# A change to a kernel

A Trainium2 kernel in raw Bass. Each change is traced through the code before it is run; then its result is given, and at the end why.

## The inputs

From the reference program:

~~~python
D_MODEL = 1024
BATCH = 1
SEQ = 512
DEPTH = 2
GRID_W = 64
CTX_LEN = 256
N_MIXERS = 2
N_GLA_LAYERS = (DEPTH + 1) // 2
N_MLA_LAYERS = DEPTH // 2
EPS = 1e-6
GLA_HEADS = 4
GLA_DK = D_MODEL // 2 // GLA_HEADS
GLA_DV = D_MODEL // GLA_HEADS
GLA_GATE_RANK = 16
GLA_GATE_NORMALIZER = 16.0
GLA_CHUNK = 64
GLA_IN = 2 * GLA_HEADS * GLA_DK + 2 * GLA_HEADS * GLA_DV
MLA_HEADS = 8
MLA_NOPE = 128
MLA_ROPE = 64
MLA_QK = MLA_NOPE + MLA_ROPE
MLA_V = 128
MLA_Q_RANK = 384
MLA_KV_RANK = 256
MLA_DOWN = MLA_Q_RANK + MLA_KV_RANK + MLA_ROPE
ROPE_THETA = 10000.0
ROPE_FREQS = MLA_ROPE // 4
Q_BLOCK = 128
D_FF = 2816
CONV_W = 3
HEAD_DIM = 64
SWA_Q_HEADS = 8
SWA_KV_HEADS = 2
WINDOW = 128
BLOCK = 128
DIFF_HEADS = 4
DIFF_QK_DIM = 64
DIFF_V_DIM = 2 * DIFF_QK_DIM
D_FF_2 = ((8 * D_MODEL // 3 + 127) // 128) * 128
CONV_WIDTH = 3
NEG = -1e30
SWA_Q = SWA_Q_HEADS * HEAD_DIM
SWA_KV = SWA_KV_HEADS * HEAD_DIM
DIFF_Q = DIFF_HEADS * 2 * DIFF_QK_DIM
DIFF_V = DIFF_HEADS * DIFF_V_DIM
def setup_inputs(seed=0):
    out = dict(first_inputs(seed))
    for name, value in second_inputs(seed + 1).items():
        if name != "x":
            out[name + "_2"] = value
    return out
def setup_inputs(seed=0):
    import zlib
    import numpy as np
    out = dict(_drawn_inputs(seed))
    spreads = {}
    factors = {'gla_gate_b': 4.126,
     'gla_out_norm': 4.358,
     'mla_q_lora_norm': 8.0,
     'mla_kv_lora_norm': 3.168,
     'mla_q_norm': 8.0,
     'mla_k_norm': 8.0,
     'ffn_conv_b': 3.029,
     'qn_a_2': 8.0,
     'kn_a_2': 8.0,
     'sink_2': 8.0,
     'qn_b_2': 5.516,
     'kn_b_2': 5.922,
     'lk2_2': 4.175,
     'subln_2': 3.916,
     'g_ffn_2': 3.25,
     'conv_b_2': 4.673}
    for name, (base, spread) in spreads.items():
        noise = np.random.default_rng([zlib.crc32(name.encode()), seed]).standard_normal(out[name].shape)
        drawn = base * np.exp(spread * noise) if base else spread * noise
        out[name] = __import__('jax').numpy.asarray(drawn.astype(out[name].dtype))
    for name, factor in factors.items():
        out[name] = (out[name] * factor).astype(out[name].dtype)
    return out
~~~

## The kernel

This version passes the check below. Parts that the changes do not touch are left out, as marked.

~~~python
from contextlib import ExitStack
import numpy as np
import concourse.bass as bass
from concourse import mybir
F32 = mybir.dt.float32
F32R = mybir.dt.float32r
I32 = mybir.dt.int32
ALU = mybir.AluOpType
ACT = mybir.ActivationFunctionType
AX = mybir.AxisListType
P = 128
D = 1024
# ... lines 13 to 15 left out
SEG_X, SEG_C = (0, NX), (NX, NT)
ALL, ONLY_X = (SEG_X, SEG_C), (SEG_X,)
# ... lines 18 to 84 left out
        self.sems, self.n, self.passed = sems, {k: 0 for k in sems}, []
    def at(self, name, lag=0, on=None):
        v = self.n[name] - lag
        return (self.sems[on or name], v) if v > 0 else None
    def next(self, name, by=1):
        self.n[name] += by
        return self.at(name)
# ... lines 92 to 202 left out
def mla_specs(QN0, QR0, MK0, MV0):
# ... lines 204 to 207 left out
    s += [dict(kind="norm", latent="kv", k=2, dmas=1, segs=ALL, half=False, dim=P, gain="kn_nope",
# ... lines 209 to 221 left out
def build(nc, A, out):
    ctx = ExitStack()
    with ctx:
# ... lines 225 to 229 left out
        T = as_loaded.enter_context(nc.sbuf_tensor("temps", [P, 6, NT], F32))
# ... lines 231 to 238 left out
        WL = sb("w_lo", [P, RING], F32R)
# ... lines 240 to 280 left out
        PS = ctx.enter_context(nc.psum_tensor("psum", [P, 8, 512], F32))
# ... lines 282 to 289 left out
        def pieces(segs):
# ... lines 291 to 294 left out
            return ((0, HALF), (HALF, HALF)) if segs is ALL else ((0, NX),)
        def width(segs):
            return NT if segs is ALL else NX
        def lin_at(t, segs, slots, upper=0):
            if segs in (SHIFTED, SHIFTED_X) and slots == 4:
                return raw_tile(ALL if segs is SHIFTED else ONLY_X, t - FFN_T[segs is SHIFTED_X])
            if segs is SHIFTED or segs is SHIFTED_X:
                a = t % slots * 1024 + (128 if segs is SHIFTED else 256)
                return PSF[:, a:a + segs[0][1]]
            if segs is ALL:
                return pair((t + upper + (2 if FFN_T[0] <= t < FFN_T[0] + 60 else 0)) % slots)
            if slots == 4:
                return PS[:, upper + (t - FFN_T[1] + 3) % 4, :]
            return PS[:, (2 * t - upper - FFN_T[1] + 3) % 4, :] if upper else PS[:, 2 * (t % 2), :]
# ... lines 309 to 353 left out
        UP_ROWS = {ALL: raw_rows(lambda k, lo: RAW_WIDE(8 * lo + k), NX, NT, 48, 1),
# ... lines 355 to 361 left out
        def raw_sum(segs):
            return pair(2) if segs is ALL else PS[:, 7, :]
        def raw_tile(segs, j):
            if segs is ALL:
# ... lines 366 to 372 left out
        def up_at(t, segs):
            return lin_at(t, segs, 4, 4 if segs is ONLY_X and t < FFN_T[1] + 60 else 0)
# ... lines 375 to 381 left out
        QA0, KA0, VA0, QB0, KB0, VB0, PT2, E2 = 8192, 10240, 10752, 11264, 13312, 15360, 17408, 19456
        names = """setup_dma x_in0 x_in1 x_in2 x_in3 x_in4 x_in5 x_in6 x_in7 pc_dma w_in0 w_in1 w_in2 w_in3 w_in4 w_in5 ada_in0 ada_in1 ada_in2 ada_in3 ada_in4 ada_in5 ada_in6 ada_in7 rows_in rows_silu block_in0 block_in1 block_in2 block_in3 late_in0 late_in1 out_dma w2_dma
            vt_in ready act_own dve_own w_hi w_lo lin_done free_a free_v
            tr_done cs_made ada_done ada_turned rows_made mod_made res_sq sq_added sum_done rs_made t_made h_hi h_done
            vt_done z_shared z_done z_taken l_made b_made exps_made ends_made ks_made lk_made qk_made q2_made kt_done kt_made sc_done mt_made
            state_done upd o_done o_taken sq_made on_made ot_done ot_taken gated u_made silu_made prod_made act_hi act_ready
            tail_sum tail_rs tail_made rot_in0 rot_in1 kpe_in rope_made down_taken key_taken v_done v_even v_odd up_taken lat_sq lat_sum kpe_squared cn_done kpe_made
            pool_own qk_split tail_hi tail_lo nm_made e_made p_made tp_done pt_made pv_done factor_made y_scaled y_hi y_done od_made
            lam_in lam_sum lam_exp sub_rs zero_made raw_hi raw_done raw_scaled dve_gate""".split()
        sems = {n: ctx.enter_context(nc.semaphore(n)) for n in names}
        def conv_col(kind, l, tap, part, half, i):
            if kind == 1:
                return v_("conv_w", l * 132 + tap * 44 + part * FT + half * FH + i)
            return v_("conv_w2", l * 66 + tap * FT + half * FH + i)
        def bias_col(kind, l, part, half, i):
            if kind == 1:
                return v_("conv_b", l * 44 + part * FT + half * FH + i)
            return v_("conv_b2", l * 22 + half * FH + i)
        GLA_ORDER = [[4, 5, 0, 1, 2, 3], [5, 4, 3, 2, 1, 0]]
        def gla_tile(h, j):
            return AF[:, W0 + (h % 2 * 8 + j) * NT:W0 + (h % 2 * 8 + j + 1) * NT]
        def gate_sums(h, d):
            return gla_tile(h, 4 + d) if h else T[:, 4 + d, :]
        def key_gates(h, d):
            return gla_tile(h, 2 + d) if h else T[:, 2 + d, :]
        def log_gate(h, d):
            if h == 0:
                return key_gates(0, d)
            if h == 1:
                return (ADA_IN[:, 0:NT], SQSUM[:, :])[d]
            return f_(QK0 + (h - 2 + 4 * d) * NT, NT)
        def keys(h, d):
            return key_gates(h, d)
        def queries(h, d):
            return gla_tile(h, d) if h else gate_sums(h, d)
        def decay(h, kind):
            return DEC[:, h % 2, kind * 2 * NCH:(kind + 1) * 2 * NCH].rearrange("p (d c) -> p d c", d=2)
        def tile_decay(h):
            return DEC[:, h % 2, 6 * NCH:7 * NCH].rearrange("p (d t) -> p d t", d=2)
        def gla_value_bank(u, r):
            return PS[:, ((4, 5, 6, 7, 2, 3), (0, 1, 4, 5, 6, 7))[u][r], :]
        def r_tile(h, v):
            return R0 + (2 * h + v) * NT
        def y_tile(h, v):
            return QK0 + (h + 4 * v) * NT
        def ffn_sum(t):
            return pair((t + (2 if t == FFN_T[0] else 0)) % 4)
        def work(d):
            return PSF[:, 2560 + d * NT:2560 + (d + 1) * NT]
        def turned(h, v):
            return PSF[:, v * NT:(v + 1) * NT] if h == GH - 1 else work(v)
        def normed_piece(t):
            return T[:, 4 + t // 3, t % 3 * 256:t % 3 * 256 + 256]
        def mixed(h):
            return AF[:, W0 + (h % 2 * 8 + 6) * NT:W0 + (h % 2 * 8 + 8) * NT].rearrange("p (a n) -> p a n", a=2)[:, :, NT // 2:NT]
        GATED = [T[:, 2, :], ADA_IN[:, 0:NT]]
        STATE = [T[:, 3, 0:512], SQSUM[:, 0:512]]
        LATENTS = ((3, NX, LC0, 384, CNQ0), (2, NT, LC0 + 3 * NX, 256, CN0), (1, NT, LC0 + 3 * NX + 2 * NT, 64, None))
        E1 = [T[:, 2 + n, :] for n in range(4)]
        KV_ROOT, KPE_ROOT, KPE_SQ = (f_(a, NT) for a in (6144, 9216, 8448))
        KV_BUFS = [X[:, 3 * t:3 * t + 3, NX:NT] for t in range(2)]
        def thirds(ap):
            return ap.rearrange("p (a b) -> p a b", a=3)
        ROOTS_AHEAD, GLA_SCORES = 4, 3 * GH
        DOWN_RS = X[:, 0:3, NX:NT]
        FIRST_KEY, LAST_KEY = 12, 19
        def key_buffer(n):
            return (T[:, 2, :], T[:, 3, :], SQSUM[:, :])[n % 3]
        def value_bank(i):
            return PS[:, (2, 3, 0, 1)[i % 4], :]
        def value_ready(i):
            return (sems["lin_done"], V_T + 1 + i // 6) if i % 6 == 5 else (sems["v_done"], i + int(i < 5))
        def value_rows(i):
            return f_(MV0 + i % 6 * D + i // 6 * NX, NX)
        def down_latent(m):
            return f_(LC0 + (m * NX if m < 3 else 3 * NX + (m - 3) * NT), NX if m < 3 else NT)
        def down_shift(m):
            return ST[:, 48 + 2 * m:50 + 2 * m]
        MLA_ROPES, ROPES, ROPE_LAG = 5, 13, 4
        MLA_TAILS = 20
        KPE_TURNED = f_(8448, NX)
        ROTATED = [ADA_IN[:, 0:NX], ADA_IN[:, NX:2 * NX]]
        KPE_HIGH = XR[:, 0:3, NX:NT]
        def key_high(h):
            return high_r((6144, 8192)[h // 2 % 2] + h % 2 * NT, NT)
        def query_high(h):
            return high_r((2048, 3072)[h // 2 % 2] + h % 2 * NX, NX)
        def rope_high(g):
            return high_r((7680, 9728)[g % 2], NX)
        PT1 = [AF[:, PT0 + i * NT:PT0 + (i + 1) * NT] for i in range(4)]
        PTB = AF[:, PT2:PT2 + 2048].rearrange("p (t q) -> p t q", q=NX)
        BAND = 9
        def band_bank(n):
            return 4 + 2 * (n % 2)
        def square_high(n):
            return TR[:, 2 * (n % 2):2 * (n % 2) + 2, NX:NT]
        def square_low(n):
            return TR[:, n % 2, 0:NX]
        SCALED_AFTER = 12
        NORMED = X[:, 2:4, NX:NT]
        FACTOR = [f_(E2 + q * 1024 + NX, NX) for q in (0, 3)]
        def one_over_sums(q):
            return f_(E2 + (1 + q // 2) * 1024 + 6 * P + q % 2 * P, P)
        def band_step(n):
            return 2 * (n - BAND) if BAND <= n < 18 else None
        def window(q):
            return max(0, q - 1), min(3, q + 1) - max(0, q - 1) + 1
        block = ctx.enter_context(nc.Block())
        const, weights = A["const"], A["weights"]
        NFIX = [C_FIX + i * PC for i in range(4)]
        @block.sync
        def _(sp):
            C = Counts(sems)
            def load(t):
                if FREED[t] > 0:
                    sp.wait_ge(sems["lin_done"], FREED[t])
                src = weights[START[t]:START[t + 1]].rearrange("(p n) -> p n", p=P)
                sp.dma_start(raw(t), src).then_inc(*C.out(f"w_in{t % N_IN}", 16))
            sp.dma_start(VT[:, :], A["vectors"]).then_inc(*C.out("vt_in", 16))
            xt = A["xt"].rearrange("p (k n) -> p k n", n=NT)
            for k in range(DT):
                sp.dma_start(X[:, k, :], xt[:, k, :]).then_inc(*C.out(f"x_in{k}", 16))
            def load_ada(k):
                sp.dma_start(ada_weights(k), A["ada_first"][k]).then_inc(*C.out(f"ada_in{k}", 16))
            def load_block(b):
                if b >= 4:
                    sp.wait_ge(sems["mod_made"], FIRST + b - 3)
                sp.dma_start(ada_block(b), A["ada"][b]).then_inc(*C.out(f"block_in{b % 4}", 16))
            load_ada(0)
            load(0)
            load_ada(1)
            load(1)
            load(2)
# ... lines 515 to 557 left out
            pool.wait_ge(sems["lin_done"], FFN_T[0] + 2)
# ... lines 559 to 577 left out
                    pool.wait_ge(sems["lin_done"], V_T + 2)
# ... lines 579 to 599 left out
        def _(pe):
# ... lines 601 to 604 left out
            def linear(n, segs, hi, lo, free, slots, ready=None, between=None, upper=0, inside=None, freed=None):
                tiles = range(C.n["lin_done"], C.n["lin_done"] + n)
                for t in tiles:
                    if inside is None:
                        pe.wait_ge(sems["w_lo"], t + 1)
                    wait(pe, C.at(free, lag=slots - 1) if freed is None else freed or None)
                    C.n[free] += 1
                n_k = ROWS[tiles[0]]
                for k in range(n_k):
# ... lines 614 to 616 left out
                    for t in tiles:
                        if inside is not None and k == 0:
                            pe.wait_ge(sems["w_lo"], t + 1)
                        for a, (w, x) in enumerate(((w_hi(t), hi), (w_hi(t), lo), (w_lo(t), hi))):
                            for s, m in pieces(segs):
                                last = mm(lin_at(t, segs, slots, upper)[:, s:s + m], w[:, c], x(k, s, m),
# ... lines 623 to 633 left out
            def norm_sum(segs, at=None):
                dst = at if at is not None else ffn_sum(C.n["lin_done"]) if segs is ALL else PS[:, 4, :]
# ... lines 636 to 660 left out
            def first_sum():
                for k in (0, 1, 2, 7, 3):
# ... lines 663 to 666 left out
                    for s, n in pieces(ALL):
# ... lines 668 to 679 left out
            linear(3, ALL, hi, lo, "free_a", 4, progress("h_done", 8), inside=ahead_of)
            def values_tile(u, c):
                t = C.n["lin_done"]
                pe.wait_ge(sems["w_lo"], t + 1)
                for r in range(NTT):
                    if c == 0:
                        if u == 0 and r == 4:
                            pe.wait_ge(*C.at("free_a", lag=1))
                        if u == 1 and r == 0:
                            pe.wait_ge(*C.at("free_a"))
# ... lines 690 to 712 left out
            for m in range(2, 24):
# ... lines 714 to 718 left out
                linear(1, ALL, hi, lo, "free_a", 2)
# ... lines 720 to 726 left out
            pe.wait_ge(*C.at("free_a"))
# ... lines 728 to 747 left out
                def at(d, t):
                    return PS[:, d, t * P:(t + 1) * P] if t < 4 else PS[:, 2, d * 256 + (t - 4) * P:d * 256 + (t - 3) * P]
# ... lines 750 to 812 left out
            residual(ALL, lambda k, a, n: r_(y_tile(k // 2, k % 2) + a, n), lambda k, a, n: r_(r_tile(k // 2, k % 2) + a, n),
# ... lines 814 to 816 left out
            def ffn(segs, raw=False):
                nt = width(segs)
                hi, lo = (raw_hi, raw_lo) if raw else (wide_of(0), wide_of(1)) if segs is ALL else (hi_of(nt), lo_of(nt))
# ... lines 820 to 824 left out
                else:
                    shifted, rows = SHIFTED if segs is ALL else SHIFTED_X, UP_ROWS[segs]
# ... lines 827 to 832 left out
                    for n, count in enumerate((0, 1, 2, 3) if segs is ALL else (0, 0, 3, 3)):
                        freed = (sems["up_taken"], base + count) if count else ()
                        linear(1, segs, hi, lo, "free_v", 4, progress("h_done", 8) if n == 0 else None, upper=upper, freed=freed)
                for half in range(2):
                    for m in range((1 if raw else FIRST_RAW + 4) * (half == 0), 2 * FH):
                        linear(1, segs, hi, lo, "free_v", 4, upper=upper)
                    residual(segs, a_hi, a_lo, progress("act_ready", FH))
            ffn(ALL)
            class Tail:
                def __init__(self):
                    self.n = 0
                def stage2(self, spec, behind):
                    par = self.n % 2
                    self.n += 1
                    pe.wait_ge(*C.at("free_a", lag=behind))
                    wait(pe, C.at("tail_sum", lag=1, on="tail_made"))
                    dst = flat(2 + par)
                    if spec["kind"] == "norm":
                        if spec["segs"] is ALL:
                            dst = pair(2 + par)
                        for s, n in pieces(spec["segs"]):
                            last = mm(dst[:, s:s + n], blk if spec["half"] else ones, T[:, par, s:s + n], start=True, stop=True)
                    else:
                        for t in range(width(spec["segs"]) // P):
                            last = pe.transpose(dst[:, t * P:(t + 1) * P], T[:, par, t * P:(t + 1) * P], ident)
                    last.then_inc(*C.out("tail_sum"))
            def pipeline(specs, lin, beside):
                tail = Tail()
                for n in range(len(specs) + 1):
                    if n < len(specs):
                        lin(n, specs[n])
                    else:
                        beside()
                    if n >= 1:
                        tail.stage2(specs[n - 1], int(n < len(specs)))
            wide_hi, wide_lo = raw_of(DOWN_ROWS, 0), raw_of(DOWN_ROWS, 1)
            pe.wait_ge(*C.at("free_v", lag=1))
            linear(1, SHIFTED_X, wide_hi, wide_lo, "down_taken", 2, progress("raw_done", 8),
                   between=lambda k: norm_sum(ALL, pair(2)) if k == 6 else None)
            def latent_sum(m):
                if m == 2:
                    pe.wait_ge(*C.next("kpe_squared"))
                    pe.wait_ge(sems["rs_made"], ROOTS_AHEAD + 1)
                else:
                    pe.wait_ge(*C.next("lat_sum"))
                segs = ONLY_X if m == 0 else ALL
                dst = PS[:, 4, :] if m == 0 else pair(2)
                src = KPE_SQ if m == 2 else SQSUM
                for s, n in pieces(segs):
                    last = mm(dst[:, s:s + n], blk if m == 2 else ones, src[:, s:s + n], start=True, stop=True)
                last.then_inc(*C.out("sum_done"))
            for m in range(1, 6):
                linear(1, SHIFTED_X if m < 3 else SHIFTED, wide_hi, wide_lo, "down_taken", 2)
                if m == 3:
                    latent_sum(0)
            C.n["free_a"] += 6
            latent_sum(1)
            specs = mla_specs(QN0, QR0, MK0, MV0)
            def lin(n, s):
                if n == 0:
                    pe.wait_ge(*C.next("cn_done", 3))
                if n == 12:
                    pe.wait_ge(*C.next("cn_done", 2))
                if s["latent"] == "q":
# ... lines 897 to 902 stand in the diff
                if n == 1:
                    pe.wait_ge(sems["rs_made"], ROOTS_AHEAD + 2)
            def value_row(i):
# ... lines 906 to 911 stand in the diff
                    pe.wait_ge(sems["v_odd" if i % 2 else "v_even"], i // 2 - 1)
                a = CN0 + i % 6 * P
                for k in range(2):
                    w = slice(k * NX, (k + 1) * NX)
                    rows_hi, rows_lo = r_(a + k * NT, P), r_(a + 1536 + k * NT, P)
                    mm(value_bank(i), rows_hi, w_hi(t)[:, w], start=(k == 0), stop=False)
                    mm(value_bank(i), rows_lo, w_hi(t)[:, w], start=False, stop=False)
                    last = mm(value_bank(i), rows_hi, w_lo(t)[:, w], start=False, stop=(k == 1))
                last.then_inc(*C.out("lin_done" if i % 6 == 5 else "v_done"))
            def first_values():
                value_row(0)
                value_row(1)
            pipeline(specs, lin, first_values)
            VM = AF[:, MV0:MV0 + 6 * D].rearrange("p (t v) -> p t v", v=D)
            first = C.n["nm_made"]
            def block_of(n):
                return 2 * (n // 8) + n % 2, n // 2 % 4
            def plain(n):
                h, q = block_of(n)
                if n % 8 == 0:
                    pe.wait_ge(sems["qk_split"], 6 + 5 * (h // 2))
                if n >= 2:
                    pe.wait_ge(sems["e_made"], n - 1)
                q_hi, q_lo = query_high(h)[:, q * P:(q + 1) * P], head_r(QN0 + h * NX + q * P, P)
                for a, m in ((0, NX), (NX, NC_)):
                    dst, k_hi, k_lo = flat(2 + n % 2)[:, a:a + m], key_high(h)[:, a:a + m], head_r(MK0 + h * NT + a, m)
                    mm(dst, q_hi, k_hi, start=True, stop=False)
                    mm(dst, q_hi, k_lo, start=False, stop=False)
                    mm(dst, q_lo, k_hi, start=False, stop=False)
            def rotated(p):
                h, q = block_of(2 * p)
                q_hi, q_lo = rope_high(h // 2)[:, q * P:(q + 1) * P], head_r(QR0 + h // 2 * NX + q * P, P)
                for a, m in ((0, NX), (NX, NC_)):
                    k_hi, k_lo = KPE_HIGH[:, a // NC_:(a + m) // NC_, :], thirds(head_r(KPE0, NT))[:, a // NC_:(a + m) // NC_, :]
                    for j, (x, w) in enumerate(((q_hi, k_hi), (q_hi, k_lo), (q_lo, k_hi))):
                        for n in (2 * p, 2 * p + 1):
                            rows = slice(64 * (n % 2), 64 * (n % 2) + 64)
                            last = mm(flat(2 + n % 2)[:, a:a + m].rearrange("p (a b) -> p a b", b=NC_), x[rows], w[rows],
                                      start=False, stop=j == 2)
                last.then_inc(*C.out("sc_done"))
            def turn(n):
                pe.wait_ge(sems["p_made"], n + 1)
                if n:
                    pe.wait_ge(sems["pt_made"], n)
                for t in range(6):
                    last = pe.transpose(flat(0)[:, t * P:(t + 1) * P], E1[n % 4][:, t * P:(t + 1) * P], ident)
                last.then_inc(*C.out("tp_done"))
            def values(n):
                h, q = block_of(n)
                pe.wait_ge(sems["pt_made"], n + 1)
                if q == 0 and h >= 2:
                    pe.wait_ge(sems["y_done"], h - 1)
                for t in range(6):
                    last = mm(PS[:, 2 + h % 2, q * P:(q + 1) * P], VM[:, t, h * P:(h + 1) * P], PT1[n % 4][:, t * P:(t + 1) * P],
                              start=(t == 0), stop=(t == 5))
                if q == 3:
                    last.then_inc(*C.out("pv_done"))
            for i in range(2, 6):
                value_row(i)
            pe.wait_ge(*C.at("tail_sum", on="tail_made"))
            pe.wait_ge(sems["rope_made"], MLA_ROPES)
            plain(0)
            plain(1)
            rotated(0)
# ... lines 976 to 999 left out
            for l in range(2):
# ... lines 1001 to 1004 left out
                first, t0 = C.n["free_a"], C.n["lin_done"]
# ... lines 1006 to 1009 left out
                        pe.wait_ge(sems["tail_rs"], normed + sum(s["kind"] == "norm" for s in specs[:n + 1]))
                    else:
                        pe.wait_ge(sems["tail_made"], tails + n + 1)
                def tail(n):
# ... lines 1014 to 1019 left out
                    else:
                        pe.wait_ge(sems["free_a"], first + n + 1)
# ... lines 1022 to 1087 left out
                    def at(k):
                        if n == 0 and k == 3:
                            sums()
                        if p is not None:
                            if k == 1:
                                scores(p)
                                scores(p + 1)
                                values(p - 2)
                                values(p - 1)
                            if k == 4:
                                turn(p)
                        if n == 17 and k == 3:
                            wide_scores(0)
                        if n and k == (6 if p is None else 5):
                            tail(n - 1)
                        if n == 17 and k == 6:
                            wide_scores(1)
                        if p is not None and k == 7:
                            turn(p + 1)
                    return at
                ready = progress("raw_done", 8)
                for n in range(18):
                    linear(1, ONLY_X, raw_hi, raw_lo, "free_a", 2, ready if n == 0 else None, between(n), t0)
# ... lines 1111 to 1169 left out
        def _(act):
            C = Counts(sems)
            eps = CF[:, C_LAM + 5:C_LAM + 6]
            def step(out_, in_, func, signal, after=None, **kw):
                wait(act, after or C.before_last())
                act.activation(out_, in_, func, **kw).then_inc(*C.out(signal))
# ... lines 1176 to 1192 left out
            def norm(segs, shift, dim=D, splits=((2, 2),)):
                t, nt = C.n["lin_done"], width(segs)
                act.wait_ge(*C.next("sum_done"))
                inverse_root(T[:, 2, 0:nt], ffn_sum(t) if segs is ALL else PS[:, 4, :], dim, "rs_made")
# ... lines 1197 to 1207 left out
            def up_norm(segs, shift):
# ... lines 1209 to 1213 left out
                for k in range(DT):
                    act.wait_ge(*C.next("t_made"))
                    for s in segs:
                        to = wide_of(0)(k, s[0], seg_n(s)) if segs is ALL else hi_of(NX)(k, s[0], seg_n(s))
# ... lines 1218 to 1251 left out
            def square(m, x, nt, added, ready):
# ... lines 1253 to 1255 left out
                step(T[:, 4 + m % 2, 0:nt] if m else SQSUM[:, 0:nt], x, ACT.Square, "res_sq")
            def ffn_up(kind, l, half, segs):
                nt = width(segs)
                for i in range(FH):
                    raw = kind == 2
                    for part in range(2):
# ... lines 1262 to 1266 left out
                        if kind == 1 or part == 0:
# ... lines 1268 to 1270 left out
                            elif half == 0 and 2 * i + part < FIRST_RAW:
                                src = raw_taken_to(segs, 2 * i + part)
                                act.wait_ge(*C.next("up_taken"))
                                if i == part == 0:
                                    act.wait_ge(sems["h_done"], (3 if segs is ALL else 4) * DT)
# ... lines 1276 to 1305 left out
            for k in range(DT):
                act.wait_ge(*C.next(f"x_in{k}", 16))
                step(FIRST_SQ[k], X[:, k, :], ACT.Square, "res_sq")
# ... lines 1309 to 1315 left out
            norm(ALL, mod_shift(0, 0), splits=((-1, 1), (0, 2), (5, 3)))
# ... lines 1317 to 1342 left out
            for m in range(25):
# ... lines 1344 to 1350 left out
                src = lin_at(t, ALL, 4 if m < 3 else 2)
                if m == 17:
                    act.wait_ge(sems["mod_made"], FIRST + MIX_BLOCKS)
                if m == 0:
                    step(f_(Z1_0, NT), src, ACT.Identity, "free_a", bias=v_("gate_one"))
                elif m <= 8:
                    step(f_(QK0 + (m - 1) * NT, NT), src, ACT.Copy, "free_a")
                else:
                    step(f_(R0 + (m - 17) * NT, NT), src, ACT.Silu, "free_a")
# ... lines 1360 to 1377 left out
                act.wait_ge(*C.next("kt_done"))
                for d in range(2):
                    step(gla_tile(h, 4 + d), work(d), ACT.Copy, "kt_made")
            def high(h):
                for v in range(2):
                    act.wait_ge(*C.next("gated"))
                    step(r_(y_tile(h, v), NT), GATED[v], ACT.Copy, "h_hi")
            def taken(h):
                act.wait_ge(*C.next("o_done"))
                for n in range(2):
                    step(T[:, 4 + n, :], PSF[:, n * NT:(n + 1) * NT], ACT.Copy, "o_taken")
            def squared_out():
                for t in range(NTT):
                    scrap = (SQSUM, T[:, 3])[t % 2][:, 512:768]
                    step(scrap, normed_piece(t), ACT.Square, "sq_made", after=C.at("o_taken") if t == 0 else None,
                         accum_out=ST[:, t:t + 1])
            def normed():
                step(ST[:, 8:8 + NTT], ST[:, 0:NTT], ACT.Ln, "act_own", after=C.at("sq_made"), scale=1.0 / 256, bias=eps)
                step(ST[:, 8:8 + NTT], ST[:, 8:8 + NTT], ACT.Exp, "act_own", after=C.at("act_own"), scale=-0.5)
                for t in range(NTT):
                    step(normed_piece(t), normed_piece(t), ACT.Identity, "on_made", after=C.at("act_own") if t == 0 else None,
                         scale=ST[:, 8 + t:9 + t])
            def turned_out(h, v):
                if v == 0:
                    act.wait_ge(*C.next("ot_done"))
                    act.wait_ge(sems["h_done"], DT + 2 * h)
                step(GATED[v], work(v), ACT.Identity, "ot_taken", scale=v_("gla_norm", v))
            keys_turned(0)
            for h in range(GH):
                early = h + 2 < GH
                if early:
                    key_exponential(h + 1, 0)
                    query_exponential(h + 1, 0)
                    key_exponential(h + 1, 1)
                    softplus(h + 2)
                if h:
                    normed()
                if h + 1 < GH and not early:
                    key_exponential(h + 1, 0)
                    query_exponential(h + 1, 0)
                if h:
                    turned_out(h - 1, 0)
                if h + 1 < GH and not early:
                    key_exponential(h + 1, 1)
                if h + 1 < GH:
                    chunk_ends(h + 1)
                if h:
                    turned_out(h - 1, 1)
                if h + 1 < GH:
                    query_exponential(h + 1, 1)
                taken(h)
                if h + 1 < GH:
                    keys_turned(h + 1)
                if h:
                    high(h - 1)
                squared_out()
            normed()
            high(GH - 1)
            residual(ALL, True, UP_ROWS[ALL])
            ffn(1, 0, ALL, mod_shift(0, 1), gain=DOWN_ROWS)
            def pipeline(specs, slots, latents):
                for n in range(len(specs) + 1):
                    latents(n)
                    if n < len(specs):
# ... lines 1442 to 1449 stand in the diff
                            src = lin_at(t, ONLY_X, slots)
                            step(T[:, par, 0:NX], src, ACT.Square, "act_own")
                            step(T[:, 2 + par, 0:NX], src, ACT.Copy, "free_a")
                    if n >= 1:
                        par, sp_ = (n - 1) % 2, specs[n - 1]
                        C.n["tail_sum"] += 1
                        if sp_["kind"] == "norm":
                            act.wait_ge(*C.at("tail_sum"))
                            nt = width(sp_["segs"])
                            src = pair(2 + par) if sp_["segs"] is ALL else PS[:, 4 + 2 * par, :]
                            inverse_root(T[:, 4 + par, 0:nt], src, sp_["dim"], "tail_rs")
            load_set(LN_EXP_SET)
            act.wait_ge(*C.next("sum_done"))
            inverse_root(DOWN_RS, thirds(pair(2)), D, "rs_made")
            def squares(m):
                n_t, nt, base, _, _ = LATENTS[m]
                wait(act, C.at("free_a"))
                for t in range(n_t):
                    step(KPE_SQ if m == 2 else T[:, t, 0:nt], f_(base + t * nt, nt), ACT.Square, "kpe_squared" if m == 2 else "lat_sq")
            def latent_root(m):
                act.wait_ge(*C.next("sum_done"))
                inverse_root((T[:, 4, 0:NX], KV_ROOT, KPE_ROOT)[m], PS[:, 4, :] if m == 0 else pair(2), LATENTS[m][3], "rs_made")
            def latent_high(m):
                n_t, nt, _, _, dst = LATENTS[m]
                for t in range(n_t):
                    act.wait_ge(*C.next("t_made"))
                    if m:
                        step(thirds(r_(dst + t * nt, nt)), KV_BUFS[t], ACT.Copy, "h_hi")
                    else:
                        step(r_(dst + t * nt, nt), T[:, 3 if t % 2 == 0 else 5, 0:nt], ACT.Copy, "h_hi")
            def latents(n):
                if n == 0:
                    latent_root(1)
                if n == 1:
                    latent_root(2)
                if n == 2:
                    latent_high(1)
                if n == 20:
                    ahead()
                    value_row(0)
            def value_row(i):
                act.wait_ge(*value_ready(i))
                step(value_rows(i), value_bank(i), ACT.Copy, "v_even")
            for m in range(6):
                ahead()
                act.wait_ge(*C.next("down_taken"))
                segs = ONLY_X if m < 3 else ALL
                for s in segs:
                    part = down_latent(m)[:, s[0]:s[1]]
                    step(part, part, ACT.Identity, "free_a" if s is segs[-1] else "act_own",
                         bias=down_shift(m)[:, 1:2] if s is SEG_C else down_shift(m)[:, 0:1])
                if m == 2:
                    squares(0)
                if m == 3:
                    latent_root(0)
                    latent_high(0)
                if m == 4:
                    squares(1)
            squares(2)
            pipeline(mla_specs(QN0, QR0, MK0, MV0), 2, latents)
            SC = float(192) ** -0.5
            def exps(n):
                b = n % 2
                act.wait_ge(*C.next("nm_made"))
# ... lines 1514 to 1541 left out
            for l in range(2):
# ... lines 1543 to 1547 left out
                def squared(n):
# ... lines 1549 to 1551 left out
                    step(T[:, n % 2, 0:NX], T[:, 2 + n % 2, 0:NX], ACT.Square if specs[n]["kind"] == "norm" else ACT.Copy, "free_a")
                    if specs[n]["kind"] == "norm":
                        step(square_high(n), halves(T[:, n % 2, 0:NX]), ACT.Copy, "tail_hi", after=C.at("free_a"))
# ... lines 1555 to 1626 left out
                def taken(j):
                    act.wait_ge(*C.next("pv_done"))
                    if j == 3:
                        step(T[:, 1, 0:NX], PS[:, 2, :], ACT.Square, "od_made")
                    step(T[:, 0, 0:NX], PS[:, 2, :], ACT.Copy, "act_own")
                    if j < 3:
                        step(T[:, 1, 0:NX], PS[:, 2, :], ACT.Square, "od_made")
# ... lines 1634 to 1658 left out
        def _(dve):
            C = Counts(sems)
            def step(op, signal, *args, after=None, **kw):
                wait(dve, after or C.before_last())
                op(*args, **kw).then_inc(*C.out(signal))
# ... lines 1664 to 1674 left out
            def up_norm(segs, gain, shift):
# ... lines 1676 to 1685 left out
                    dve.wait_ge(sems["lin_done"], t + j + 1)
# ... lines 1687 to 1689 left out
                for k in range(DT):
# ... lines 1691 to 1693 left out
                    for s in segs:
                        hi, lo = [wide_of(n)(k, s[0], seg_n(s)) if segs is ALL else (hi_of, lo_of)[n](NX)(k, s[0], seg_n(s)) for n in range(2)]
# ... lines 1696 to 1730 left out
            def residual(segs, gate, squares, upper=0, rows=None):
                nt = width(segs)
                for m in range(8):
# ... lines 1734 to 1741 left out
                    for s in segs:
                        x = X[:, m, s[0]:s[1]]
                        step(stt, "free_v" if s is segs[-1] else "dve_own", x, lin_at(t, segs, 4, upper)[:, s[0]:s[1]], gate(m, s), x,
# ... lines 1745 to 1768 left out
            def ffn_up(kind, l, half, segs):
                nt = width(segs)
                for i in range(FH):
                    raw = kind == 2
                    for part in range(2):
# ... lines 1774 to 1779 left out
                        if raw and part == 0:
                            dve.wait_ge(*C.at("lin_done"))
                            src = SCALED[i % 2]
                            step(tt, "raw_scaled", halves(src), halves(lin_at(t, segs, 4)), RS, ALU.mult)
# ... lines 1784 to 1791 left out
                    else:
                        step(tt, "free_v", T[:, 3, 0:nt], lin_at(t, segs, 4), T[:, 2, 0:nt], ALU.mult)
# ... lines 1794 to 1798 left out
            def ffn(kind, l, segs, gain, shift, gate, last=False, next_gain=None):
# ... lines 1800 to 1803 left out
                for half in range(2):
                    ffn_up(kind, l, half, segs)
                    if half == 1 and segs is ALL:
# ... lines 1807 to 1847 left out
            def first_scaled(k):
                for s in ALL:
                    step(stt, "t_made" if s is SEG_C else "dve_own", T[:, (0, 1, 3)[k % 3], s[0]:s[1]], X[:, k, s[0]:s[1]],
                         gain(k, s), T[:, 2, s[0]:s[1]], ALU.mult, ALU.mult)
            def first_low(k):
                dve.wait_ge(*C.next("h_hi"))
                for s in ALL:
# ... lines 1855 to 1970 left out
                step(tt, "h_done", r_(r_tile(h, v), NT), GATED[v], r_(y_tile(h, v), NT).bitcast(F32), ALU.subtract)
            decayed_key(0, 0)
            decayed_key(0, 1)
            far_decays(0)
            dve.wait_ge(*C.next("exps_made", 2))
            for d in range(2):
                decayed_queries(0, d)
            dve.wait_ge(sems["lin_done"], 25)
            scaled_keys(0)
            for d in range(2):
                lifted_keys(0, d)
            ahead()
            gains(0, 1)
            for h in range(GH):
                ahead_of = h + 1 < GH
                if h >= 2:
                    gated(h - 2, (1,))
                masked(h, h >= 2)
                update(h, 0)
                update(h, 1)
                late = h == GH - 2
                if late:
                    running_sum(h + 1, 0)
                elif ahead_of:
                    log_gates(h + 2)
                update(h, 2)
                if late:
                    running_sum(h + 1, 1)
                elif ahead_of:
                    decayed_key(h + 1, 0)
                update(h, 3)
                if ahead_of:
                    decayed_key(h + 1, 0 if late else 1)
                if h and ahead_of:
                    gated(h - 1, (0,))
                update(h, 4)
                if late:
                    decayed_key(h + 1, 1)
                if ahead_of:
                    decayed(h + 1)
                else:
                    gated(h - 1)
                    for v in range(2):
                        low(h - 1, v)
            gated(GH - 1)
            for v in range(2):
                low(GH - 1, v)
            residual(ALL, mod_col(0, 16), True, 1, UP_ROWS[ALL])
            ffn(1, 0, ALL, mod_gain(0, 1), mod_col(0, 24), mod_col(0, 40), next_gain=DOWN_ROWS)
            def rotate(dst, key=False):
                r = (C.n["rope_made"] - 1) % 2
                dve.wait_ge(*C.next("kpe_in" if key else f"rot_in{r}", 32))
                step(tt, "dve_own", SQSUM[:, 0:NX], KPE_TURNED if key else ROTATED[r], CP[:, PC_SIN:PC_SIN + NX], ALU.mult)
                step(tt, "dve_own", dst, dst, CP[:, PC_COS:PC_COS + NX], ALU.mult)
                step(tt, "rope_made", dst, dst, SQSUM[:, 0:NX], ALU.add, after=C.at("dve_own"))
            def pipeline(specs, latents):
                def tail(n):
                    s_ = specs[n]
                    nt = width(s_["segs"])
                    C.n["tail_sum"] += 1
                    dve.wait_ge(*C.next("tail_rs"))
                    step(stt, "tail_made", head_f(s_["dst"], nt), key_buffer(n) if n >= FIRST_KEY else T[:, 2 + n % 2, 0:nt], v_(s_["gain"]),
                         T[:, 4 + n % 2, 0:nt], ALU.mult, ALU.mult)
                for n in range(len(specs) + 1):
                    latents(n)
                    if FIRST_KEY <= n <= LAST_KEY:
                        t = C.n["lin_done"]
                        dve.wait_ge(sems["lin_done"], t + 1)
                        dve.wait_ge(sems["tail_made"], n - 1 if n < FIRST_KEY + 2 else n - 2)
                        step(cp, "key_taken", key_buffer(n), lin_at(t, ALL, 2), after=C.at("rope_made") if n == FIRST_KEY + 2 else None)
                    if n < len(specs):
                        ahead()
                    if 1 <= n <= FIRST_KEY:
                        tail(n - 1)
                    if n >= FIRST_KEY + 2:
                        tail(n - 2)
                    if n == len(specs):
                        tail(n - 1)
                    if n >= ROPE_LAG and specs[n - ROPE_LAG].get("rope") is not None:
                        rotate(head_f(specs[n - ROPE_LAG]["rope"], NX))
            dve.wait_ge(*C.next("rs_made"))
            def taken(m):
                t = C.n["lin_done"] - 1
                src = lin_at(t, SHIFTED_X if m < 3 else SHIFTED, 2)
                dve.wait_ge(*C.at("lin_done"))
                step(cp, "dve_own", down_shift(m), src[:, NX:NX + 2])
                to = down_latent(m)
                step(tt, "down_taken" if m < 3 else "dve_own", halves(to[:, 0:NX]), halves(src[:, 0:NX]), DOWN_RS[:, 0:2], ALU.mult)
                if m >= 3:
                    step(tt, "down_taken", to[:, NX:NT], src[:, NX + 2:WIDE], DOWN_RS[:, 2], ALU.mult)
            def latent_sum(m):
                nt, n_t = NX if m == 0 else NT, 3 - m
                dve.wait_ge(*C.next("lat_sq", n_t))
                for t in range(1, n_t):
                    step(tt, "lat_sum" if t == n_t - 1 else "dve_own", SQSUM[:, 0:nt],
                         T[:, 0, 0:nt] if t == 1 else SQSUM[:, 0:nt], T[:, t, 0:nt], ALU.add, after=None if t == 1 else C.at("dve_own"))
            def latent(m):
                n_t, nt, base, _, dst = LATENTS[m]
                dve.wait_ge(*C.next("rs_made"))
                for t in range(n_t):
                    buf = T[:, 3 if t % 2 == 0 else 5, 0:nt]
                    step(stt, "t_made", buf, f_(base + t * nt, nt), v_("q_lora", t), T[:, 4, 0:nt], ALU.mult, ALU.mult)
                    dve.wait_ge(*C.next("h_hi"))
                    a = dst + t * nt
                    step(tt, "cn_done", r_(a + 1536, nt), buf, r_(a, nt).bitcast(F32), ALU.subtract)
            def latents(n):
                _, nt, base, _, dst = LATENTS[1]
                if n == 0:
                    dve.wait_ge(*C.next("rs_made"))
                    for t in range(2):
                        step(stt, "t_made", KV_BUFS[t], thirds(f_(base + t * nt, nt)), v_("kv_lora", t), thirds(KV_ROOT), ALU.mult, ALU.mult)
                if n == 1:
                    dve.wait_ge(*C.next("rs_made"))
                    step(stt, "kpe_made", head_f(KPE0, nt), f_(LATENTS[2][2], nt), v_("kn_rope"), KPE_ROOT, ALU.mult, ALU.mult)
                if n == 2:
                    for t in range(2):
                        dve.wait_ge(*C.next("h_hi"))
                        a = dst + t * nt
                        step(tt, "cn_done", thirds(r_(a + 1536, nt)), KV_BUFS[t], thirds(r_(a, nt).bitcast(F32)), ALU.subtract)
                if n == ROPE_LAG:
                    dve.wait_ge(*C.next("pc_dma", 16))
                    rotate(head_f(KPE0, NX), True)
                if n == 20:
                    ahead()
                    value_row(1)
            def value_row(i):
                dve.wait_ge(*value_ready(i))
                step(cp, "v_odd", value_rows(i), value_bank(i))
            for m in range(6):
                ahead()
                taken(m)
                if m == 2:
                    latent_sum(0)
                if m == 3:
# ... lines 2105 to 2153 left out
            for l in range(2):
# ... lines 2155 to 2196 left out
                def scaled(n):
                    dve.wait_ge(sems["lin_done"], t0 + n + 1)
                    step(tt, "raw_scaled", halves(T[:, 2 + n % 2, 0:NX]), halves(lin_at(t0 + n, ONLY_X, 2, t0)), RS, ALU.mult,
# ... lines 2200 to 2262 left out
                for n in range(16):
# ... lines 2264 to 2269 left out
                    else:
                        dve.wait_ge(*C.at("lin_done"))
                        x = X[:, n // 2, 0:NX]
                        step(tt, "free_v", x, lin_at(t, ONLY_X, 2, t0), x, ALU.add)
# ... lines 2274 to 2300 left out
~~~

## The check

Each version is built for the chip and then run in the instruction-level simulator with its race detector on. The run must end, and the outputs must be finite and agree with the reference within bounds. A version can fail by a data race, a semaphore race, a deadlock, NaN or inf, wrong values, a read of memory that it has not written, or a refusal by the build. The simulator fills memory that was never written with NaN and refuses most reads of bytes that still belong to an earlier tile. The race detector takes semaphore waits and drains, with what follows from them, as order. Queue order serves between TensorE's matmuls and transposes, except in the row-tile case below; on another engine it does not order a compute instruction's write after an earlier compute instruction's read, whatever the distance. It also counts as data races, when nothing orders them, two engines on one PSUM bank and 32-partition quadrant, reads included; two matmuls from different row tiles of one tiling mode into one bank and quadrant; and two Pool instructions in which different Q7 cores both read or both write the same 16 partitions, the cores being counted from each operand's start partition. A wait on an engine's compute instruction covers its earlier compute instructions. Most reads of SBUF or PSUM bytes last written under another tensor's name are refused, padding included.

## Change 1, to the kernel above

~~~diff
--- before.py
+++ after.py
@@ -897,6 +897,8 @@
                     h2, l2 = (lambda k, a, m: r_(CNQ0 + k * NX + a, m)), (lambda k, a, m: r_(CNQ0 + 1536 + k * NX + a, m))
                 else:
                     h2, l2 = (lambda k, a, m: r_(CN0 + k * NT + a, m)), (lambda k, a, m: r_(CN0 + 1536 + k * NT + a, m))
+                if n >= FIRST_KEY + 2:
+                    pe.wait_ge(*C.next("key_taken"))
                 linear(1, s["segs"], h2, l2, "free_a", 2)
                 if n == 0:
                     latent_sum(2)
@@ -906,6 +908,8 @@
                 t = C.n["lin_done"]
                 if i % 6 == 0:
                     pe.wait_ge(sems["w_lo"], t + 1)
+                if i in (0, 2):
+                    pe.wait_ge(*C.next("key_taken"))
                 if i < 4:
                     pe.wait_ge(*C.at("free_a", lag=int(i < 2)))
                 else:
@@ -1442,8 +1446,8 @@
                         par, sp_ = n % 2, specs[n]
                         t = ahead()
                         if n >= FIRST_KEY:
-                            act.wait_ge(*C.next("key_taken"))
-                            step(T[:, par, :], key_buffer(n), ACT.Square, "free_a")
+                            act.wait_ge(*C.at("lin_done"))
+                            step(T[:, par, :], lin_at(t, ALL, slots), ACT.Square, "free_a")
                         else:
                             act.wait_ge(*C.at("lin_done"))
                             wait(act, C.at("tail_sum", on="tail_made"))
~~~

### Trace

1. Hunks in order.
 - `lin`: for n ≥ 14 PE takes `C.next("key_taken")` before `linear(1, s["segs"], h2, l2, "free_a", 2)`.
 - `value_row`: PE takes `C.next("key_taken")` for i = 0 and 2.
 - ACT `pipeline`, n ≥ 12: the wait on `key_taken` becomes `C.at("lin_done")`. The source of Square moves from `key_buffer(n)` (T[:,2], T[:,3], SQSUM in SBUF) to `lin_at(t, ALL, slots)`, a PSUM pair. The output stays T[:, par, :] and the signal stays `free_a`.

2. Counts of `key_taken`. DVE increments it in `step(cp, "key_taken", key_buffer(n), lin_at(t, ALL, 2), ...)` for `FIRST_KEY <= n <= LAST_KEY`, so n = 12..19, values 1..8. PE waits at n = 14 for 1 (copy of tile 12), at n = 15 for 2, at n = 19 for 6 (tile 17). `first_values` runs row 0 with 7 (tile 18), and row 2 waits for 8 (tile 19). With two slots each wait covers the tile two back, whose pair is rewritten. The reuse of the pair is covered against DVE by these waits, and against ACT by `free_a` with lag 1 (lag 0 for rows 2 and 3). The counts match 8.

3. Can the new PE waits deadlock? Trip n = 14: PE needs copy 12. DVE issues it at its trip 12 after `lin_done` for tile 12 and `tail_made` ≥ 11, that is tails 0..10, and `tail(10)` ran in trip 11. The copy needs nothing from `lin(14)`. Trip n = 16: PE needs copy 14, which needs `tail_made` ≥ 12; tail 11 ran in DVE trip 12. Trip n = 19: PE needs copy 17, with `tail_made` ≥ 15; tail 14 ran in DVE trip 16, and its root comes from `stage2(14)`, issued by PE after `lin(15)`. Row 0 needs copy 18: tail 15 ran in trip 17 and depends on `stage2(15)`, issued after `lin(16)`. No cycle in the printed lines.

4. Is the new ACT operand legal and written? ScalarE may read PSUM, and `lin_done` covers the matmuls of the tile. DVE's `lin_at(t, ALL, 2)` and ACT's `lin_at(t, ALL, slots)` have `slots` = 2 from `pipeline(mla_specs(...), 2, latents)`. Both therefore name the same pair for tile n. The body of ACT's `ahead` is left out, but the query branch already uses its returned t in the same `lin_at` form for the current tile. So the data is right; the question is who else is on those banks.

5. Does anything order ACT's Square of tile n against DVE's copy of tile n? Take n = 12.
 - ACT: `act.wait_ge(*C.at("lin_done"))`, then Square reads the pair. The removed line `act.wait_ge(*C.next("key_taken"))` was the wait on this copy, and it is replaced by a wait on PE only.
 - DVE: `dve.wait_ge(sems["lin_done"], t + 1)` and `tail_made` ≥ 11, then `cp` reads the same pair.
 Could ACT be behind copy 12 through PE? ACT has consumed `tail_sum` for spec 10 in its trip 11; `stage2(10)` waits on `free_a` and an earlier `tail_made`. Neither is copy 12. PE's first `key_taken` wait is in `lin(14)`, after tile 12, so it does not order either.
 Could DVE be behind Square 12? Its last ACT wait before copy 12 is `tail_rs` in `tail(10)`, incremented in ACT trip 11 before Square 12. `tail_made` is DVE's own. No edge there.

6. Middle trip n = 16. DVE before copy 16 has done `tail(13)`, whose root came from ACT trip 14, before Square 16. ACT before Square 16 has consumed `tail_sum` of spec 14; PE issued that after `lin(15)`, which waited for copy 13. `stage2(14)` also waits for `tail_made` 14 at most. Copy 16 is not covered. Last trip n = 19: `lin(19)` waits only for copy 17, so the completed tile implies nothing about copy 19. Unordered again, on all eight trips.

7. Is read against read harmless? The Trainium skill's PSUM page says ScalarE-read with VectorE-read on one bank and quadrant raises `PSUM_COLLISION` and colliding readers get wrong data. The check counts the same, reads included. Both engines read all 128 partitions and all NT columns of the pair, so bank and quadrant coincide.

8. Remaining place: buffers freed of ACT. `key_buffer(n)` is now read only by DVE's tail `stt`, and `tail_made` ≥ n − 2 before copy n (n − 1 at n = 12 and 13) holds tails 0..n−3 (0..n−2 there), covering the three-deep rotation. T[:, par, :] is rewritten after ACT consumed `tail_sum` of spec n−2. Both close.

9. Weighing. Counts, progress and values hold. The fault is that from tile 12 ACT's Square and DVE's copy both start on the same `lin_done` increment and share the pair with no edge in either direction. Forecast: a race report for a PSUM bank shared by ACT and DVE.

Verdict before the run: it fails with a data race (chance of passing: 4 in 100).

### Result

The version failed with a data race.

~~~text
PsumBankConflict: PSUM bank conflict (core 0): DVE READ(psum) and the earlier Activation READ(psum) both use PSUM bank 2, partitions 0-31, and nothing orders them: the earlier instruction is Activation instruction #576 and engine DVE is only synchronized with Activation instructions through #574.
Prior Instruction I-17919 : ACT Activation wait:S[tail_rs]>=11 out=[dt.float32@temps_set:[[4608, 128], [1, 768]]] in=[dt.float32@psum_set+1152:[[4096, 128], [1, 768]], 0, 1, 0] func=ActivationFunctionType.Square  update:S[free_a]++1
Current Instruction I-23463 : DVE TensorCopy wait:S[w_lo]>=113 out=[dt.float32@temps_set+1536:[[4608, 128], [1, 768]]] in=[dt.float32@psum_set+1152:[[4096, 128], [1, 768]]]  update:S[key_taken]++1
~~~

## Trying a fix

Step 5 found it. ACT #576 (I-17919, `tail_rs` >= 11, output T[:, 0]) is Square 12, and DVE's I-23463 is copy 12, both reading from psum+1152 in bank 2. DVE is synchronized only through ACT #574, so Square must wait for the copy.

~~~diff
--- before.py
+++ after.py
@@ -1448,4 +1448,5 @@
                         if n >= FIRST_KEY:
                             act.wait_ge(*C.at("lin_done"))
+                            act.wait_ge(*C.next("key_taken"))
                             step(T[:, par, :], lin_at(t, ALL, slots), ACT.Square, "free_a")
                         else:
~~~

At n = 12..19 ACT takes `key_taken` 1..8, one per copy, so Square n reads the PSUM pair only after copy n has finished, and `free_a` then covers both readers. Copy n needs tails only up to n - 3, whose roots ACT made by trip n - 2, so no cycle forms. PE's waits become redundant but reachable. The remaining risk is a second fault hidden behind the first or an order resting on left-out helpers; it looks small. Chance of passing: 92 in 100.

The patched version passed the check.

The run confirms that with the wait back the check finds nothing else in the simulator; the patched version was not run on a chip. It cures the fault, and Square still reads PSUM. It gives up one line of the change, ACT's freedom from the copy. The forecast's "Copy n needs tails only up to n - 3" is false at n = 12 and 13, which need tails up to n - 2, with roots from trip n - 1; no cycle follows.

## Why change 1 failed

Two engines may not read one PSUM bank and quadrant unordered: the check counts it, and the Trainium skill's PSUM page measures it. Before the change, `act.wait_ge(*C.next("key_taken"))` put ACT behind DVE's copy, and Square read the SBUF copy. On a chip the page gives error 1004 and mostly wrong data if the reads overlap, which is likely, since both wait for the same `lin_done`; no such run is shown.

The trace in hindsight. The forecast was right and for the right cause; steps 5 and 7 decided it, and both hold.

Step 4 rested partly on the left-out body of `ahead`; the equal PSUM operands in the message settle that both engines read one pair. The patched version keeps the PE waits, so step 3's absence of a cycle is supported in the simulator.

To carry over. When a consumer is moved from an SBUF copy to the PSUM source of that copy, check that the two engines' reads of the same bank and 32-partition quadrant are ordered: waiting on the same producer orders neither against the other, and read against read counts.
